# A change to a kernel

A Trainium2 kernel in Tile. Each change is traced through the code before it is run; then its result is given, and at the end why.

## The inputs

From the reference program:

~~~python
D_MODEL = 1024
BATCH = 1
SEQ = 128
DEPTH = 2
DEC_BATCH = 1
DEC_SEQ = 1024
PAST_LEN = 128
GRID_W = 64
N_ADA = 6
D_FF = 4 * D_MODEL
EPS = 1e-6
NEG_INF = -1e30
Q_BLOCK = 128
ROPE_THETA = 10000.0
POOL_WIDTH = D_MODEL // 2
POOL_WINDOWS = (2, 4, 8, 16)
N_POOL_GROUPS = len(POOL_WINDOWS)
POOL_GROUP = POOL_WIDTH // N_POOL_GROUPS
MLA_HEADS = 8
MLA_NOPE = 64
MLA_ROPE = 32
MLA_QK = MLA_NOPE + MLA_ROPE
MLA_V = 64
Q_LORA = 256
KV_LORA = 128
SPLIT0 = (POOL_WIDTH, POOL_WIDTH + Q_LORA, POOL_WIDTH + Q_LORA + KV_LORA)
IN0_WIDTH = POOL_WIDTH + Q_LORA + KV_LORA + MLA_ROPE
OUT0_WIDTH = POOL_WIDTH + MLA_HEADS * MLA_V
NA_HEADS = 16
NA_HEAD_DIM = D_MODEL // NA_HEADS
NA_KH = 8
NA_KW = 16
kernel_name = "hybrid_pool_mla_natten_diffusion_step"
~~~

The reference program's inputs, by name, type and shape:

~~~text
x_prompt: float32 [1, 128, 1024]
x_sample: float32 [1, 1024, 1024]
cache_l0_mla_ckv: float32 [1, 128, 128]
cache_l0_mla_krope: float32 [1, 128, 32]
cache_l1_na_k: float32 [1, 128, 16, 64]
cache_l1_na_v: float32 [1, 128, 16, 64]
c: float32 [1, 1024]
c_ctx: float32 [1024]
w_ada_l0: float32 [1024, 6144]
b_ada_l0: float32 [6144]
norm_mix_l0: float32 [1024]
norm_mlp_l0: float32 [1024]
w_mlp1_l0: float32 [1024, 4096]
w_mlp2_l0: float32 [4096, 1024]
w_in_l0: float32 [1024, 928]
q_lora_norm_l0: float32 [256]
kv_lora_norm_l0: float32 [128]
w_q_up_l0: float32 [256, 768]
w_kv_up_l0: float32 [128, 1024]
mla_q_norm_l0: float32 [96]
mla_k_norm_l0: float32 [96]
w_pool_l0: float32 [4, 128, 128]
pool_scale_l0: float32 [512]
w_out_l0: float32 [1024, 1024]
w_ada_l1: float32 [1024, 6144]
b_ada_l1: float32 [6144]
norm_mix_l1: float32 [1024]
norm_mlp_l1: float32 [1024]
w_mlp1_l1: float32 [1024, 4096]
w_mlp2_l1: float32 [4096, 1024]
w_in_l1: float32 [1024, 3072]
na_q_norm_l1: float32 [64]
na_k_norm_l1: float32 [64]
rel_bias_l1: float32 [16, 15, 31]
w_out_l1: float32 [1024, 1024]
~~~

## The kernel

This version passes the check below. Parts that the changes do not touch are left out, as marked.

~~~python
import math
from itertools import islice
from contextlib import ExitStack
import numpy as np
import concourse.bass as bass
import concourse.tile as tile
from concourse import mybir
from concourse._compat import with_exitstack
F32 = mybir.dt.float32
F32R = mybir.dt.float32r
AF = mybir.ActivationFunctionType
ALU = mybir.AluOpType
AX = mybir.AxisListType
PSUM = bass.MemoryType.PSUM
P = 128
D = 1024
KD = 8
SEQ = 128
NS = 1024
TOK = NS + SEQ
CH = 384
NCH = 3
HC = 288
EPS = 1e-6
FF = 4096
NSLOT = 36
NOSYNC = mybir.DependencyInfo(mybir.DependencyClass.NoSync, mybir.DependencyReason.DATA)
LAG = 4
OPV = (0, 2, 4)
SE = (1, 1, 1, 1)
HV = 0
VE = (1, 1)
LE = (0, 1, 1, 0, 1, 1, 1, 1)
XS, PSH, OW, OA, OB = (11, 11, 12, 12, 13, 13, 14, 14), (14, 14, 15, 15), 10, 8, 6
NBG = 6
NEARLY = 2
GRID = 64
ROWS = NS // GRID
ROPE_THETA = 10000.0
NA_SCALE = 0.125
NEG = -1e30
ORDER = np.arange(NS).reshape(ROWS, 8, 8).transpose(1, 0, 2).reshape(-1)
def chunk_parts(ch, w=CH):
    a, b = ch * w, (ch + 1) * w
    out = []
    if a < NS:
        out.append((a, min(b, NS), 0))
    if b > NS:
        out.append((max(a, NS), b, 1))
    return out
class Slots:
    def __init__(self, pool, n):
        self.pool, self.freed, self.clock = pool, {i: -1 for i in range(n)}, 0
        self.owner = {}
    def alloc(self, name, dt=F32):
        self.clock += 1
        i = min(self.freed, key=lambda s: (self.freed[s], s))
        del self.freed[i]
        t = self.pool.tile([P, TOK], dt, tag=f"s{i}", name=f"{name}_{self.clock}")
        self.owner[id(t)] = (i, t)
        return t
    def free_ap(self, ap):
        for key, (i, t) in list(self.owner.items()):
            if t.tensor is ap.tensor:
                self.free(t)
    def free(self, *tiles):
        for t in tiles:
            self.clock += 1
            i, _ = self.owner.pop(id(t))
            self.freed[i] = self.clock
VEC = {}
_n = 0
for _name, _w in [("bada0", 48), ("bada1", 48), ("nmix0", 8), ("nmlp0", 8), ("nmix1", 8), ("nmlp1", 8),
                  ("qln", 2), ("kln", 1), ("qn_nope", 1), ("qn_rope", 1), ("qn_swap", 1),
                  ("kn_nope", 1), ("kn_rope", 1), ("kn_swap", 1), ("pscale", 4), ("naq", 1), ("nak", 1), ("cond", 16)]:
    VEC[_name] = (_n, _w)
    _n += _w
NVEC = _n
@with_exitstack
def hybrid_kernel(ctx: ExitStack, tc: tile.TileContext, I, O, stop=99, dbg=None):
    nc = tc.nc
    dbg = dbg or {}
    cst = ctx.enter_context(tc.tile_pool(name="cst", bufs=1))
    wpool = ctx.enter_context(tc.tile_pool(name="wpool", bufs=1))
    spool = ctx.enter_context(tc.tile_pool(name="spool", bufs=1))
    tpool = ctx.enter_context(tc.tile_pool(name="tpool", bufs=5))
    psum = ctx.enter_context(tc.tile_pool(name="psum", bufs=1, space=PSUM))
    dpool = ctx.enter_context(tc.tile_pool(name="dpool", bufs=1, space=bass.MemoryType.DRAM))
    S = Slots(spool, NSLOT)
    nc.scalar.preload_act_table_set("natural_log_exp_and_others")
    def T(name, dt=F32):
        return tpool.tile([P, 512], dt, tag="t", name=name)
    def PS(name, tag="pa"):
        return psum.tile([P, 512], F32, tag=tag, name=name, bufs={"pa": 3, "pb": 3, "pc": 2}[tag])
    def DR(name, shape, dt=F32R):
        return dpool.tile(shape, dt, tag=name, name=name)
    def dma(out, in_):
        nc.sync.dma_start(out.bitcast(F32) if out.dtype == F32R else out,
                          in_.bitcast(F32) if in_.dtype == F32R else in_)
    def run(g):
        for _ in g:
            pass
    def chain(*gs):
        for g in gs:
            yield from g
    mxi = []
    def after(i, j):
        tc.add_manual_dep(i.ins, j.ins.name, NOSYNC, reason="order")
        return i
    def weave(*gs):
        gs = [[g, n, 0] for g, n in gs]
        while gs:
            g = min(gs, key=lambda e: (e[2] + 1) / e[1])
            g[2] += 1
            try:
                next(g[0])
            except StopIteration:
                gs.remove(g)
    vec = cst.tile([P, NVEC], F32, name="vec")
    ones = cst.tile([P, P], F32, name="ones")
    ident = cst.tile([P, P], F32, name="ident")
    identr = cst.tile([P, P], F32R, name="identr")
    sel8 = cst.tile([P, 6, 8], F32, name="sel8")
    sel8r = cst.tile([P, 6, 8], F32R, name="sel8r")
    ecnt = cst.tile([P, 4, 16], F32, name="ecnt")
    trash = cst.tile([P, 512], mybir.dt.bfloat16, name="trash")
    def V(name, k=0):
        o = VEC[name][0] + k
        return vec[:, o:o + 1]
    def W(tag, name=None):
        return wpool.tile([P, 1024], F32 if tag == "wr" else F32R, tag=tag, name=name or tag, bufs=3 if tag == "wr" else 4)
    def wsplit(src, e=1):
        r = W("wr")
        dma(r, src)
        hi, lo = W("wh"), W("wl")
        nc.scalar.copy(hi, r)
        (nc.gpsimd if e else nc.vector).tensor_sub(lo, r, hi)
        return hi, lo
    def wtile(w, n=8, width=P):
        return [(w[0][:, k * width:(k + 1) * width], w[1][:, k * width:(k + 1) * width]) for k in range(n)]
    dma(vec, I["vec"])
    dma(ones, I["ones"])
    dma(ident, I["ident"])
    sil = cst.tile([P, 2 * KD], F32, name="sil")
    se, sl = cst.tile([P, 2 * KD], F32, name="se"), cst.tile([P, 2 * KD], F32, name="sl")
    cc = vec[:, VEC["cond"][0]:VEC["cond"][0] + 2 * KD]
    nc.scalar.activation(se, cc, AF.Exp, scale=-1.0)
    nc.vector.tensor_scalar_add(se, se, 1.0)
    nc.vector.reciprocal(sl, se)
    nc.vector.tensor_mul(sil, cc, sl)
    silu_d = DR("silud", [KD, 2, P], F32)
    silu = []
    def silu_load():
        silu[:] = [S.alloc(f"silu{i}") for i in range(2)]
        for i in range(2):
            dma(silu[i][:, :D].rearrange("p (k f) -> p k f", k=KD), silu_d[:, i, :].partition_broadcast(P))
    def free_silu():
        S.free(*silu)
        yield
    ada = [cst.tile([P, 48, 2], F32, name=f"ada{i}") for i in range(2)]
    def ada_gen(layer, fs):
        rs = [S.alloc("wada") for _ in range(2)]
        for f in fs:
            r = rs[f % 2]
            dma(r[:, :D], I["wada1"][f] if layer else I["wada0t"][f - 16])
            for i in range(2):
                a = ada[layer][:, f, i:i + 1]
                for q in range(2):
                    nc.vector.tensor_tensor_reduce(trash, r[:, q * 512:q * 512 + 512],
                                                   silu[i][:, q * 512:q * 512 + 512], scale=1.0,
                                                   scalar=a if q else 0.0, op0=ALU.mult, op1=ALU.add, accum_out=a)
                    yield
            if f % 8 == 7:
                ada_bias(layer, f // 8, ada[layer][:, f - 7:f + 1, :])
        S.free(*rs)
    def ada_bias(layer, part, src):
        a = ada[layer][:, 8 * part:8 * part + 8, :]
        b0 = VEC[f"bada{layer}"][0] + 8 * part
        nc.vector.tensor_add(a, src, vec[:, b0:b0 + 8].unsqueeze(2).to_broadcast([P, 8, 2]))
        if part in (1, 4):
            n0 = VEC[("nmix" if part == 1 else "nmlp") + str(layer)][0]
            nb = vec[:, n0:n0 + 8].unsqueeze(2).to_broadcast([P, 8, 2])
            nc.vector.scalar_tensor_tensor(a, a, 1.0, nb, op0=ALU.add, op1=ALU.mult)
    def ada_mat(part):
        ps = [PS("ps_a", "pc") for _ in range(2)]
        for k in range(KD):
# ... lines 187 to 191 left out
            S.free(r)
            yield
        row = S.alloc("arow")
        for q in range(2):
# ... lines 196 to 200 left out
        ada_bias(0, part, pt[:, 0:16].rearrange("p (k i) -> p k i", i=2))
        yield
    bg = []
    def background(n=1):
        for _ in range(n):
            while bg:
                try:
                    next(bg[0])
                    break
                except StopIteration:
                    bg.pop(0)
    def adav(layer, which, k, i):
        return ada[layer][:, which * 8 + k, i:i + 1]
    def rsqrt(v, y0, t):
        nc.scalar.activation(t, v, AF.Ln)
        nc.scalar.activation(y0, t, AF.Exp, scale=-0.5)
        nc.vector.tensor_mul(t, y0, y0)
        nc.vector.scalar_tensor_tensor(t, v, -0.5, t, op0=ALU.mult, op1=ALU.mult)
        nc.vector.scalar_tensor_tensor(y0, t, 1.5, y0, op0=ALU.add, op1=ALU.mult)
    def norm_stats(x, ch, w=CH):
        cs = slice(ch * w, ch * w + w)
        nt = S.alloc("nt")
        a, b, y = (nt[:, i * w:i * w + w] for i in range(3))
        for k in range(KD):
            eng, t = (nc.vector, a) if k % 2 == 0 else (nc.gpsimd, b)
            if k < 2:
                nc.scalar.activation(t, x[k][:, cs], AF.Square)
            else:
                u = T("sq")[:, :w]
                nc.scalar.activation(u, x[k][:, cs], AF.Square)
                eng.tensor_add(t, t, u)
        nc.vector.tensor_add(a, a, b)
        ps = PS("ps_n", "pb")[:, :w]
        nc.tensor.matmul(ps, ones, a, start=True, stop=True)
        nc.vector.tensor_scalar(a, ps, 1.0 / D, EPS, op0=ALU.mult, op1=ALU.add)
        rsqrt(a, y, b)
        return nt, y
    def norm_apply(x, hh, hl, ch, layer, which, stats, width=CH):
# ... lines 239 to 260 left out
    def quad_apply(x, ch, layer, stats):
        c0 = ch * HC
        nt, y = stats
        q = [S.alloc("hq") for _ in range(2)]
        for k in range(KD):
            for a, b, i in chunk_parts(ch, HC):
                g, sh = adav(layer, 4, k, i), adav(layer, 3, k, i)
                o = k % 4 * HC + a - c0
                t = q[k // 4][:, o:o + b - a]
                nc.vector.scalar_tensor_tensor(t, x[k][:, a:b], g, y[:, a - c0:b - c0], op0=ALU.mult, op1=ALU.mult)
                nc.scalar.activation(t, t, AF.Identity, bias=sh)
        S.free(nt)
        return q
    def alloc_h():
        return [S.alloc(f"hh{k}", F32R) for k in range(KD)], [S.alloc(f"hl{k}", F32R) for k in range(KD)]
    def square_sum(ps8, t, src, start, stop):
        n = src.shape[1]
        sq, hi, lo = T("sqf")[:, :n], T("sqh", F32R)[:, :n], T("sql", F32R)[:, :n]
        nc.scalar.activation(hi, src, AF.Square)
        nc.scalar.activation(sq, src, AF.Square)
        nc.vector.tensor_sub(lo, sq, hi)
        nc.tensor.matmul(ps8, sel8r[:, t, :], hi, start=start, stop=False)
        nc.tensor.matmul(ps8, sel8r[:, t, :], lo, start=False, stop=stop)
    def mm3(ps, ws, hs, c0, c1):
        n = len(ws)
        for k in range(n):
            wh, wl = ws[k]
            hh, hl = hs[k]
            nc.tensor.matmul(ps, wh, hl[:, c0:c1], start=k == 0, stop=False)
            nc.tensor.matmul(ps, wl, hh[:, c0:c1], start=False, stop=False)
            nc.tensor.matmul(ps, wh, hh[:, c0:c1], start=False, stop=k == n - 1)
    def residual(x, m, ch, ps, layer, which):
        for a, b, i in chunk_parts(ch):
            g = adav(layer, 3 * which + 2, m, i)
            nc.vector.scalar_tensor_tensor(x[m][:, a:b], ps[:, a - ch * CH:b - ch * CH], g, x[m][:, a:b],
                                           op0=ALU.mult, op1=ALU.add)
    NB = FF // 256
    def operand(src, n):
        hi, lo = S.alloc("bh", F32R), S.alloc("bl", F32R)
        if n % 3 == 2:
            nc.vector.tensor_copy(hi, src)
        else:
            nc.scalar.copy(hi, src)
        (nc.vector if n in OPV else nc.gpsimd).tensor_sub(lo, src, hi)
        return hi, lo
    def operands(left, right):
        b11, b21, b12, b22 = *left, *right
        t1, t2 = S.alloc("t1"), S.alloc("t2")
        nc.vector.tensor_sub(t1, b12, b11)
        o = {1: operand(b11, 0)}
        S.free(b11)
        nc.vector.tensor_sub(t2, b22, t1)
        o[2] = operand(b21, 1)
        o[6] = operand(t2, 2)
        nc.vector.tensor_sub(b12, b22, b12)
        o[7] = operand(b12, 3)
        S.free(b12)
        o[5] = operand(t1, 4)
        S.free(t1)
        nc.vector.tensor_sub(b21, b21, t2)
        S.free(t2)
        o[4] = operand(b21, 5)
        S.free(b21)
        o[3] = operand(b22, 6)
        S.free(b22)
        return o
    def mlp(x, ops, layer, tail):
        def wpair(j):
            r1, r2 = W("wr"), W("wr")
# ... lines 330 to 340 left out
            def split(i, c, src, *ps):
                h, l = hs[i][:, c], ls[i][:, c]
                nc.scalar.copy(h, src)
                e[LE[min(ps)]].tensor_sub(l, src, h)
                for n, p in enumerate(ps):
                    u = slice(n * 512, n * 512 + 512)
                    r[p] = (h[:, u], l[:, u])
# ... lines 348 to 354 left out
            return r
        def first(j, ops):
            w = wpair(j)
            u, scr = S.alloc("u"), S.alloc("scr")
            p1, u2, u4, p7 = (scr[:, i * HC:i * HC + HC] for i in range(4))
            c11, c12, c21, c22 = (u[:, i * HC:i * HC + HC] for i in range(4))
            def product(p):
                wh, wl = w[p]
                hh, hl = ops[p]
                ps = PS("ps1")[:, :HC]
                for k in range(4):
                    a, b = slice(k * P, k * P + P), slice(k * HC, k * HC + HC)
                    nc.tensor.matmul(ps, wh[:, a], hl[:, b], start=k == 0, stop=False)
                    nc.tensor.matmul(ps, wl[:, a], hh[:, b], start=False, stop=False)
                    nc.tensor.matmul(ps, wh[:, a], hh[:, b], start=False, stop=k == 3)
                return ps
# ... lines 371 to 386 left out
        def w2(j):
            return [wsplit(I[f"w2_{layer}"][j + kk * NB], VE[kk]) for kk in (0, 1)]
        def second_half(grp, hid, ws, c):
            for m in range(KD):
                second_tile(grp, hid, ws, m, c)
# ... lines 392 to 407 left out
        def second(grp, j, hid):
            ws = w2(j)
            for m in range(KD):
                for c in range(2):
                    second_tile(grp, hid, ws, m, c)
            S.free(*hid)
        for grp in range(2):
            prev = first(0, ops)
            for j in range(NB - 1):
                if grp == 0 and j == NB - 3:
                    background(10 ** 6)
                    qs = [quad_apply(x, ch, layer, norm_stats(x, ch, HC)) for ch in (2, 3)]
                nxt = first(j + 1, ops)
                if j == NB - 2:
                    background(10 ** 6)
                    S.free(*[t for p in ops.values() for t in p])
                    if grp == 0:
                        ops = operands(*qs)
                    else:
                        tail(0)
# ... lines 428 to 440 left out
    def load_x(ch):
        for k in range(KD):
            dma(x[k][:, ch * CH:ch * CH + CH], I["xT"][k][:, ch * CH:ch * CH + CH])
    load_x(0)
    stats = [norm_stats(x, 0)]
    run(ada_mat(1))
    run(ada_mat(0))
    ws = [wtile(wsplit(I["win0"][4 + g])) for g in range(4)]
    hh, hl = alloc_h()
    norm_apply(x, hh, hl, 0, 0, 0, stats[0])
    for ch in range(1, NCH):
# ... lines 452 to 473 left out
    def by_block(nat):
        return nat.rearrange("p (r i c) -> p i r c", i=8, c=8)
    for ch in range(NCH):
        c0 = ch * CH
        for g in range(4):
            ps = PS("ps_i")[:, :CH]
            mm3(ps, ws[g], hs, c0, c0 + CH)
            for a, b, i in chunk_parts(ch):
# ... lines 482 to 484 left out
                else:
                    nc.scalar.copy(by_block(ain[g][:, 8:8 + NS])[:, a // P:b // P],
                                   src.rearrange("p (i r c) -> p i r c", r=ROWS, c=8))
    silu_load()
    bg.append(ada_gen(0, range(16, 16 + 8 * NEARLY)))
    def window(a, b, c, g, n, e):
        w, L = 2 << g, n + 16
# ... lines 492 to 504 left out
    def pool_gen():
        for g in range(4):
            b, c = S.alloc("wb"), S.alloc("wc")
            cur, sc = window(ain[g], b, c, g, NS, nc.gpsimd)
            yield
            pl = S.alloc("pooled")
            pooled.append(pl)
# ... lines 512 to 517 left out
            S.free(b, c, ain[g])
            yield
        S.free(aip)
    rkv, kraw = S.alloc("rkv"), S.alloc("kraw")
# ... lines 522 to 543 left out
    for m in (2, 3, 0, 1):
        w = wtile(wsplit(I["win0"][m]))
        for ch in range(NCH):
# ... lines 547 to 561 left out
            background(NBG)
    run(pg)
    dma(O["ckv"], rkv[:, NS:])
    dma(O["krope"], kraw[0:32, NS:])
# ... lines 566 to 595 left out
    def head_rstd(ps8, dim, cs, nt, r, rows=slice(0, 8)):
        n = cs.stop - cs.start
        v, y, t = (nt[rows, i * CH:i * CH + n] for i in range(3))
        nc.vector.tensor_scalar(v, ps8, 1.0 / dim, EPS, op0=ALU.mult, op1=ALU.add)
        rsqrt(v, y, t)
        nc.vector.tensor_copy(r[0][rows, cs], y)
        nc.vector.tensor_sub(r[1][rows, cs], y, r[0][rows, cs])
    def bcast(ps, t, r, cs, rows=slice(0, 8)):
        nc.tensor.matmul(ps, bc8[rows, t, :], r[0][rows, cs], start=True, stop=False)
        nc.tensor.matmul(ps, bc8[rows, t, :], r[1][rows, cs], start=False, stop=True)
    pp = [S.alloc(f"pp{i}") for i in range(2)]
    def split_store(raw, ncols, dst, i):
        hi, lo = S.alloc("fh", F32R), raw.bitcast(F32R)
        c = slice(0, ncols)
        nc.scalar.copy(hi[:, c], raw[:, c])
        nc.gpsimd.tensor_sub(lo[:, c], raw[:, c], hi[:, c])
        dma(dst[0][i], hi[:, c])
        dma(dst[1][i], lo[:, c])
        S.free(hi)
    wkf = S.alloc("wkf")[:, :1024]
    dma(wkf, I["wkvup"])
    wk = wsplit(I["wkvup"])
    wq = [wsplit(I["wqup"][k]) for k in range(2)]
    tk = [S.alloc(f"tk{t}") for t in range(4)]
    nt = S.alloc("nt")
    rk8, rk8c = (S.alloc("rkh", F32R), S.alloc("rkl", F32R)), (bcs[:, 768:768 + P], bcs[:, 768 + P:1024])
    for ch in range(NCH + 1):
        cache = ch == NCH
        n = P if cache else CH
        cs = slice(0, P) if cache else slice(ch * CH, ch * CH + CH)
        ps8 = PS("ps8", "pb")[0:8, :n]
        for t in range(4):
            ps = PS("ps_k")[:, :n]
            if cache:
                nc.tensor.matmul(ps, wkf[:, t * P:t * P + P], ckvc, start=True, stop=True)
                nc.scalar.copy(tkc[:, t * P:t * P + P], ps)
            else:
                mm3(ps, [(wk[0][:, t * P:t * P + P], wk[1][:, t * P:t * P + P])], [ckv], ch * CH, ch * CH + CH)
                nc.scalar.copy(tk[t][:, cs], ps)
            sq = T("sqk")[:, :n]
            nc.scalar.activation(sq, ps, AF.Square)
            nc.tensor.matmul(ps8, sel8[:, t, :], sq, start=t == 0, stop=False)
        nc.tensor.matmul(ps8, ones[0:32, 0:8], ksc if cache else ksq[0:32, cs], start=False, stop=True)
        head_rstd(ps8, 96, cs, nt, rk8c if cache else rk8)
    S.free(ksq)
    tq = [S.alloc(f"tq{t}") for t in range(6)]
    qrows = slice(32, 40)
    def query_chunk(ch):
        c0 = ch * CH
        cs = slice(c0, c0 + CH)
        ps8 = PS("ps8", "pb")[qrows, :CH]
        for t in range(8):
            ps = PS("ps_q")[:, :CH]
            mm3(ps, [(w[0][:, t * P:t * P + P], w[1][:, t * P:t * P + P]) for w in wq], qlat, c0, c0 + CH)
            if t < 6:
                sq = T("sqq")[:, :CH]
                nc.scalar.activation(sq, ps, AF.Square)
                nc.tensor.matmul(ps8, sel8[:, t, :], sq, start=t == 0, stop=t == 5)
                nc.scalar.copy(tq[t][:, cs], ps)
            if 4 <= t < 6:
                nc.vector.scalar_tensor_tensor(tq[t][:, cs], tq[t][:, cs], V("qn_rope"), rc[:, cs],
                                               op0=ALU.mult, op1=ALU.mult)
            elif t >= 6:
                sw = T("sw")[:, :CH]
                nc.vector.scalar_tensor_tensor(sw, ps, V("qn_swap"), rs[:, cs], op0=ALU.mult, op1=ALU.mult)
                nc.vector.tensor_add(tq[t - 2][:, cs], tq[t - 2][:, cs], sw)
        head_rstd(ps8, 96, cs, nt, rk8, qrows)
    def key_tile(t):
        raw = tk[t] if t < 4 else S.alloc("kro")
        for ch in range(NCH):
            ps = PS("ps_b", "pb")[:, :CH]
            bcast(ps, t, rk8, slice(ch * CH, ch * CH + CH))
            for a, b, i in chunk_parts(ch):
                o = pp[1][:, t * P:t * P + P] if i else raw[:, a:b]
                pp_ = ps[:, a - ch * CH:b - ch * CH]
                if t < 4:
                    nc.vector.scalar_tensor_tensor(o, raw[:, a:b], V("kn_nope"), pp_, op0=ALU.mult, op1=ALU.mult)
                else:
                    nc.vector.tensor_mul(o, krr[:, a:b], pp_)
        ps = PS("ps_b", "pb")[:, :P]
        bcast(ps, t, rk8c, slice(0, P))
        if t < 4:
            nc.vector.scalar_tensor_tensor(raw[:, NS:], tkc[:, t * P:t * P + P], V("kn_nope"), ps, op0=ALU.mult, op1=ALU.mult)
        else:
            nc.vector.tensor_mul(raw[:, NS:], kr4c, ps)
        split_store(raw, TOK, kd_n if t < 4 else kd_r, t if t < 4 else t - 4)
        S.free(raw)
    def query_tile(t):
        raw = tq[t]
        for ch in range(NCH):
            ps = PS("ps_b", "pb")[:, :CH]
            bcast(ps, t, rk8, slice(ch * CH, ch * CH + CH), qrows)
            for a, b, i in chunk_parts(ch):
                o = pp[0][:, t * P:t * P + P] if i else raw[:, a:b]
                pp_ = ps[:, a - ch * CH:b - ch * CH]
                if t < 4:
                    nc.vector.scalar_tensor_tensor(o, raw[:, a:b], V("qn_nope"), pp_, op0=ALU.mult, op1=ALU.mult)
                else:
                    nc.vector.tensor_mul(o, raw[:, a:b], pp_)
        split_store(raw, NS, qd_n if t < 4 else qd_r, t if t < 4 else t - 4)
        S.free(raw)
    for ch in range(NCH):
        query_chunk(ch)
    S.free(*[t for p in qlat for t in p], rc, rs, nt)
    for t in (4, 0):
        key_tile(t)
        query_tile(t)
    for t in (5, 1, 2, 3):
        key_tile(t)
        query_tile(t)
    S.free(krr, *rk8, bcs)
    vp = S.alloc("vp")
    def value_gen():
        for tt in range(10):
            ps = PS("ps_v")
            if tt < 9:
                ck = slice(tt * P, tt * P + P)
                nc.tensor.matmul(ps, ckv[0][:, ck], wk[1][:, 512:], start=True, stop=False)
                nc.tensor.matmul(ps, ckv[1][:, ck], wk[0][:, 512:], start=False, stop=False)
                nc.tensor.matmul(ps, ckv[0][:, ck], wk[0][:, 512:], start=False, stop=True)
            else:
                nc.tensor.matmul(ps, ckvc, wkf[:, 512:], start=True, stop=True)
            if tt == 8:
                nc.scalar.copy(vp[:, :512], ps)
            else:
                vs = S.alloc("vst", F32R)
                split_values(vs[:, :D], ps)
                dma(vd0[min(tt, 8)], vs[:, :D])
                S.free(vs)
            yield
        S.free(*ckv, small)
        S.free_ap(wkf)
    def mix_gen():
        wp = wsplit(I["wpool"])
        for g in range(4):
            mx = pooled[g]
            ph, pl = S.alloc("ph", F32R), S.alloc("pl", F32R)
            nc.scalar.copy(ph, mx)
            nc.gpsimd.tensor_sub(pl, mx, ph)
            for ch in range(NCH):
                ps = PS("ps_p")[:, :CH]
                mm3(ps, [(wp[0][:, g * P:g * P + P], wp[1][:, g * P:g * P + P])], [(ph, pl)], ch * CH, ch * CH + CH)
                nc.scalar.activation(mx[:, ch * CH:ch * CH + CH], ps, AF.Copy, scale=V("pscale", g))
                yield
            S.free(ph, pl)
    def wout_chunk(layer, half, q):
        w = wsplit(I[f"wout{layer}"][half, q])
        return [[(w[0][:, (m * 4 + k) * P:(m * 4 + k + 1) * P], w[1][:, (m * 4 + k) * P:(m * 4 + k + 1) * P])
                 for k in range(4)] for m in range(2)]
    def out_first(layer, acts):
        for q in range(4):
            ws = wout_chunk(layer, 0, q)
            for mi in range(2):
                for ch in range(NCH):
                    ps = PS("ps_o")[:, :CH]
                    mm3(ps, ws[mi], acts, ch * CH, ch * CH + CH)
                    residual(x, 2 * q + mi, ch, ps, layer, 0)
                    yield
    def out_second(layer, acts):
        ws = [wout_chunk(layer, 1, q) for q in range(4)]
        st, qs = {}, []
        for ch in range(4):
            for m in range(KD):
                ps = PS("ps_o", ("pa", "pc")[m % 2])[:, :HC]
                mm3(ps, ws[m // 2][m % 2], acts, ch * HC, ch * HC + HC)
                for a, b, i in chunk_parts(ch, HC):
                    nc.vector.scalar_tensor_tensor(x[m][:, a:b], ps[:, a - ch * HC:b - ch * HC], adav(layer, 2, m, i),
                                                   x[m][:, a:b], op0=ALU.mult, op1=ALU.add)
            if ch < 2:
                st[ch] = norm_stats(x, ch, HC)
            if 0 < ch < 3:
                qs.append(quad_apply(x, ch - 1, layer, st[ch - 1]))
        ops = operands(*qs)
        free_acts(acts)
        return ops
    def split_acts(ops):
        acts = []
        for o in ops:
            a = (S.alloc("oh", F32R), S.alloc("ol", F32R))
            acts.append(a)
            nc.vector.tensor_copy(a[0], o)
            nc.vector.tensor_sub(a[1], o, a[0])
            S.free(o)
        return acts
    def free_acts(acts):
        for a in acts:
            S.free(*a)
    def prompt_softmax(ps, nh, scale, w, o):
        st = w[:, 1024 + o // 8:1024 + o // 8 + 16]
        mx, den = st[:, 0:nh], st[:, 8:8 + nh]
        nc.vector.reduce_max(mx, ps[:, :nh * P].rearrange("p (h k) -> p h k", h=nh), axis=AX.X)
        nc.vector.tensor_scalar_mul(mx, mx, -scale)
        pe, pts = w[:, o:o + nh * P], w[:, 512 + o:512 + o + nh * P]
        for i in range(nh):
            nc.scalar.activation(pe[:, i * P:i * P + P], ps[:, i * P:i * P + P], AF.Exp, scale=scale,
                                 bias=mx[:, i:i + 1], accum_out=den[:, i:i + 1])
        nc.vector.reciprocal(den, den)
        p3 = pe.rearrange("p (h k) -> p h k", h=nh)
        nc.vector.tensor_mul(p3, p3, den.unsqueeze(2).to_broadcast([P, nh, P]))
        yield
        pt = PS("ps_t")
        for i in range(nh):
            nc.tensor.transpose(pt[:, i * P:i * P + P], pe[:, i * P:i * P + P], ident)
        nc.scalar.copy(pts, pt[:, :nh * P])
        yield
    oat = S.alloc("oat")
    def context_gen0():
        ctxqk = []
        for i in range(2):
            d = DR(f"ctxqk{i}", [P, 6, P], F32)
            dma(d, pp[i][:, :768].rearrange("p (t c) -> p t c", t=6))
            S.free(pp[i])
            t = S.alloc("ctxqk")[:, :1024].rearrange("p (h c) -> p h c", h=8)
            for a in range(2):
                dma(t[0:64].rearrange("p (t a) c -> p t a c", a=2)[:, :, a, :], d[64 * a:64 * a + 64, 0:4, :])
            for a in range(4):
                dma(t[64:96].rearrange("p (r i) c -> p r i c", i=4)[:, :, a, :], d[32 * a:32 * a + 32, 4:6, :])
            ctxqk.append(t)
        yield
        w = S.alloc("ctxw")
        for r in range(2):
            ps = PS("ps_s")
            for i in range(4):
                h = 4 * r + i
                nc.tensor.matmul(ps[:, i * P:i * P + P], ctxqk[0][0:96, h], ctxqk[1][0:96, h], start=True, stop=True)
            yield from prompt_softmax(ps, 4, 96 ** -0.5, w, 0)
            pts = w[:, 512:1024]
            po = PS("ps_po")
            for i in range(4):
                h = 4 * r + i
                nc.tensor.matmul(po[64 * (h % 2):64 * (h % 2) + 64, (i // 2) * P:(i // 2) * P + P],
                                 vp[:, 64 * h:64 * h + 64], pts[:, i * P:i * P + P], start=True, stop=True)
            nc.scalar.copy(oat[:, r * 256:r * 256 + 256], po[:, :256])
            yield
        S.free(vp, w)
        for t in ctxqk:
            S.free_ap(t)
    onest = S.alloc("ones")
    nc.gpsimd.memset(onest[0:1], 1.0)
    onesr = DR("onesr", [1, TOK])
    dma(onesr, onest[0:1].bitcast(F32R))
    S.free(onest)
    mrow = [DR(f"mrow{i}", [8, P]) for i in range(2)]
    scale0 = 96 ** -0.5
    def load_qk(h):
        qh, kh = S.alloc("qh", F32R), S.alloc("kh", F32R)
        n0, r0 = 64 * (h % 2), 32 * (h % 4)
        dma(qh[0:64, :NS], qd_n[0][h // 2, n0:n0 + 64, :])
        dma(qh[64:96, :NS], qd_r[0][h // 4, r0:r0 + 32, :])
        dma(kh[0:64, :], kd_n[0][h // 2, n0:n0 + 64, :])
        dma(kh[64:96, :], kd_r[0][h // 4, r0:r0 + 32, :])
        dma(kh[96:97, :], onesr)
        return qh, kh
    def load_rest(h):
        ql, kl, v = (S.alloc(n, F32R) for n in ("ql", "kl", "v"))
        n0, r0 = 64 * (h % 2), 32 * (h % 4)
        dma(ql[0:64, :NS], qd_n[1][h // 2, n0:n0 + 64, :])
        dma(ql[64:96, :NS], qd_r[1][h // 4, r0:r0 + 32, :])
        dma(kl[0:64, :], kd_n[1][h // 2, n0:n0 + 64, :])
        dma(kl[64:96, :], kd_r[1][h // 4, r0:r0 + 32, :])
        load_v(vd0, h, v)
        return ql, kl, v
    def load_v(vd, h, v):
        dma(v.rearrange("p (t f) -> p t f", t=9), vd[:, :, P * h:P * h + P].rearrange("t p f -> p t f"))
    def split_values(o, src):
        s4 = src.rearrange("p (g e f) -> p g e f", e=2, f=64)
        o4 = o.rearrange("p (g e f) -> p g e f", e=4, f=64)
        hi, lo = o4[:, :, 0:4:3], o4[:, :, 1:3]
        nc.scalar.copy(hi, s4)
        nc.vector.tensor_sub(lo, s4, hi)
    def put_max(st, row, dst, d):
        m = st[:, 32:40]
        if len(row.shape) > 2:
            nc.vector.reduce_max(m, row, axis=AX.X, negate=True)
        else:
            nc.vector.tensor_scalar_mul(m, row, -1.0)
        pt = PS("ps_mt", "pb")[0:8, 0:P]
        nc.tensor.transpose(pt, m, ident)
        r = cst.tile([P, P], F32R, tag="row", name="row")
        nc.scalar.copy(r[0:8, 0:P], pt)
        dma(d, r[0:8, 0:P])
        if dst is not None:
            dma(dst, d.rearrange("a b -> (a b)").unsqueeze(0))
    def max_units(h, qk):
        qh, kh = qk
        st = cst.tile([P, 64], F32, tag="stat", name="stat", bufs=2)
        part = st[:, 0:24].rearrange("p (a b) -> p a b", a=8)
        for qt in range(8):
            for ch in range(NCH):
                ps = PS("ps_m", "pb")[:, :CH]
                mxi.append(nc.tensor.matmul(ps, qh[0:96, qt * P:qt * P + P], kh[0:96, ch * CH:ch * CH + CH], start=True, stop=True))
                nc.vector.reduce_max(part[:, qt, ch:ch + 1], ps, axis=AX.X)
                yield
        put_max(st, part, qh[96:97, :NS], mrow[h % 2])
        yield
    def recip_pair(opair, den):
        y = S.alloc("ry")
        c = slice(0, NS)
        nc.scalar.activation(y[:, c], den[:, c], AF.Ln)
        nc.scalar.activation(y[:, c], y[:, c], AF.Exp, scale=-1.0)
        nc.gpsimd.tensor_mul(den[:, c], den[:, c], y[:, c])
        nc.vector.scalar_tensor_tensor(den[:, c], den[:, c], 2.0, y[:, c], op0=ALU.subtract, op1=ALU.mult)
        nc.vector.scalar_tensor_tensor(opair[:, c], opair[:, c], -1.0, den[:, c], op0=ALU.mult, op1=ALU.mult)
        S.free(y, den)
    deferred = []
    def later(n=1):
        for _ in range(n):
            if deferred:
                deferred.pop(0)()
    def finish_half(par, half, po, ac, opair, den, last, store=None, ac_slot=True):
        qs = slice(half * 512, half * 512 + 512)
        a = T("pva")
        nc.scalar.copy(a[par:par + 64], po[64 - par:128 - par])
        nc.vector.tensor_add(opair[par:par + 64, qs], po[par:par + 64], a[par:par + 64])
        def sums():
            pd = PS("ps_d")
            nc.tensor.matmul(pd[par:par + 64], ones[:, 0:64], ac[:, qs], start=True, stop=True)
            nc.scalar.copy(den[par:par + 64, qs], pd[par:par + 64])
            if half and ac_slot:
                S.free(ac)
            if last:
                recip_pair(opair, den)
                if store is not None:
                    dma(store, opair[:, :NS])
                    S.free(opair)
        deferred.append(sums)
    def attend_units(h, qk, rest, opair, den):
        (qh, kh), (ql, kl, vv) = qk, rest
        v = vv.rearrange("p (t f) -> p t f", t=9)
        ac = S.alloc("ac")
        held = None
        for half in range(2):
            qs = slice(half * 512, half * 512 + 512)
            po = PS("ps_pv", "pc")
            for kt in range(9):
                if held is None:
                    held, n = (S.alloc("p"), S.alloc("phi", F32R), S.alloc("plo", F32R)), 0
                u = slice(512 * n, 512 * n + 512)
                ks = slice(kt * P, kt * P + P)
                ps = PS("ps_st")
                st = nc.tensor.matmul(ps, kl[0:96, ks], qh[0:96, qs], start=True, stop=False)
                if len(mxi) >= LAG:
                    after(st, mxi[-LAG])
                nc.tensor.matmul(ps, kh[0:96, ks], ql[0:96, qs], start=False, stop=False)
                nc.tensor.matmul(ps, kh[0:97, ks], qh[0:97, qs], start=False, stop=True)
                p_ = ac[:, qs] if kt == 0 else held[0][:, u]
                h_, l_ = held[1][:, u], held[2][:, u]
                nc.scalar.activation(h_, ps, AF.Exp, scale=scale0)
                nc.scalar.activation(p_, ps, AF.Exp, scale=scale0)
                nc.vector.tensor_sub(l_, p_, h_)
                if kt:
                    nc.gpsimd.tensor_add(ac[:, qs], ac[:, qs], p_)
                nc.tensor.matmul(po, v[:, kt, :], h_, start=kt == 0, stop=False)
                nc.tensor.matmul(po, v[:, kt, :], l_, start=False, stop=kt == 8)
                n += 1
                if n == 2:
                    S.free(*held)
                    held = None
                if kt == 6:
                    later()
                yield
            finish_half(64 * (h % 2), half, po, ac, opair, den, half and h % 2)
        yield
    background(10 ** 6)
    S.free(*silu)
    qks = {0: load_qk(0), 1: load_qk(1)}
    weave((chain(max_units(0, qks[0]), max_units(1, qks[1])), 50), (chain(value_gen(), context_gen0()), 17),
          (mix_gen(), 13))
    rest = load_rest(0)
    opairs = []
    for h in range(8):
        if h % 2 == 0:
            op, den = S.alloc(f"o{h}"), S.alloc("den")
            opairs.append(op)
            nc.vector.tensor_copy(op[:, NS:], oat[:, (h // 2) * P:(h // 2) * P + P])
        gs = [(attend_units(h, qks[h], rest, op, den), 19)]
        if h < 7:
            nrest = load_rest(h + 1)
        if h < 6:
            qks[h + 2] = load_qk(h + 2)
            gs.append((max_units(h + 2, qks[h + 2]), 27))
        weave(*gs)
        S.free(*qks[h], *rest)
        rest = nrest
    later(2)
    S.free(oat)
    x = [S.alloc(f"x{k}") for k in range(KD)]
    for k in range(KD):
        dma(x[k], I["xT"][k])
    silu_load()
    run(ada_gen(0, range(16 + 8 * NEARLY, 40)))
    S.free(*silu)
    acts = split_acts(pooled)
    run(out_first(0, acts))
    free_acts(acts)
    acts = split_acts(opairs)
    ops = out_second(0, acts)
    xd = DR("xd", [KD, P, TOK], F32)
    silu_load()
    run(ada_gen(0, range(40, 48)))
    bg.append(chain(ada_gen(1, range(24)), free_silu()))
    raws = []
    st, h = {}, []
    def tail0(ch):
        if ch == -1:
            silu_load()
            bg.append(chain(ada_gen(1, range(24, 48)), free_silu()))
            return
        if ch == 0:
            raws.append([S.alloc("nr") for _ in range(4)])
            h.extend(alloc_h())
        st[ch] = norm_stats(x, ch, HC)
        if ch:
            norm_apply(x, *h, ch - 1, 1, 0, st[ch - 1], HC)
        if ch == 3:
            norm_apply(x, *h, ch, 1, 0, st[ch], HC)
    mlp(x, ops, 0, tail0)
    hh, hl = h
    for k in range(KD):
        dma(xd[k], x[k])
    S.free(*x)
    hs = list(zip(hh, hl))
    qd = [DR(f"qd1{i}", [8, P, NS]) for i in range(2)]
    kd = [DR(f"kd1{i}", [8, P, TOK]) for i in range(2)]
    vd = DR("vd1", [9, P, 2 * D])
    nc.vector.tensor_scalar_mul(V("naq"), V("naq"), NA_SCALE)
    bcf = S.alloc("bcf")
    dma(bcf[0:8, :768], I["bc8"])
    bcs = S.alloc("bcs", F32R)
    nc.scalar.copy(bcs[0:8, :768], bcf[0:8, :768])
    bc8 = bcs[:, :768].rearrange("p (t f) -> p t f", t=6)
    S.free(bcf)
    pq, pk, pv = S.alloc("pq"), S.alloc("pk"), S.alloc("pv")
    r, vr = S.alloc("ctx"), S.alloc("ctxv")
    dma(r[:, :D], I["k_cache"])
    dma(vr[:, :D], I["v_cache"])
    hi, lo = S.alloc("ctxh", F32R), S.alloc("ctxl", F32R)
    nc.scalar.copy(hi[:, :D], r[:, :D])
    nc.gpsimd.tensor_sub(lo[:, :D], r[:, :D], hi[:, :D])
    for t, d in ((hi, kd[0]), (lo, kd[1])):
        dma(d[:, :, :P].rearrange("a p c -> p a c"), t[:, :D].rearrange("p (a c) -> p a c", a=8))
    S.free(r, hi, lo)
    for i in range(2):
        vs = S.alloc("vst", F32R)
        split_values(vs[:, :D], vr[:, i * 512:i * 512 + 512])
        dma(vd[8][:, i * D:i * D + D], vs[:, :D])
        S.free(vs)
    S.free(vr)
    raws.append([S.alloc("nr") for _ in range(4)])
    nts, fhs = [S.alloc("nt") for _ in range(2)], [S.alloc("fh", F32R) for _ in range(2)]
    r8s = [(S.alloc("r8h", F32R), S.alloc("r8l", F32R)) for _ in range(2)]
    for g in range(4):
        raw, r8 = raws[g % 2], r8s[g % 2]
        pairs = (2 * g, 2 * g + 1, 2 * g, 2 * g + 1)
        order = [(t, ch) for t in range(4) for ch in range(NCH)]
        if g == 0:
            order.sort(key=lambda e: e[1])
        ws = {}
        for t, ch in order:
            if t not in ws:
                ws[t] = wtile(wsplit(I["win1"][t // 2 * 8 + pairs[t]]))
            c0 = ch * CH
            ps = PS("ps_n1")[:, :CH]
            mm3(ps, ws[t], hs, c0, c0 + CH)
            nc.scalar.copy(raw[t][:, c0:c0 + CH], ps)
        for ch in range(NCH):
            cs = slice(ch * CH, ch * CH + CH)
            ps8 = PS("ps8", "pb")[0:8, :CH]
            for t in range(4):
                square_sum(ps8, t, raw[t][:, cs], t == 0, t == 3)
            head_rstd(ps8, 64, cs, nts[(NCH * g + ch) % 2], r8)
        for ch in range(NCH):
            for t in range(4):
                wn = "naq" if t < 2 else "nak"
                pp_ = pq if t < 2 else pk
                ps = PS("ps_b", "pb")[:, :CH]
                bcast(ps, t, r8, slice(ch * CH, ch * CH + CH))
                for a, b, i in chunk_parts(ch):
                    o = pp_[:, pairs[t] * P:pairs[t] * P + P] if i else raw[t][:, a:b]
                    nc.vector.scalar_tensor_tensor(o, raw[t][:, a:b], V(wn), ps[:, a - ch * CH:b - ch * CH],
                                                   op0=ALU.mult, op1=ALU.mult)
        for t in range(4):
            hi, lo = fhs[t % 2], raw[t].bitcast(F32R)
            nc.scalar.copy(hi[:, :NS], raw[t][:, :NS])
            nc.gpsimd.tensor_sub(lo[:, :NS], raw[t][:, :NS], hi[:, :NS])
            dst, o = (qd, 0) if t < 2 else (kd, P)
            dma(dst[0][pairs[t], :, o:o + NS], hi[:, :NS])
            dma(dst[1][pairs[t], :, o:o + NS], lo[:, :NS])
        if g == 2:
            S.free(*raw, *r8)
    S.free(bcs, *nts, *fhs, *r8s[1], *raws[1])
    def load_na(h):
        kk, qq, ta = S.alloc("kk", F32R), S.alloc("qq", F32R), S.alloc("ta")
        p, n0 = h // 2, 64 * (h % 2)
        rows = slice(n0, n0 + 64)
        dma(kk[0:64], kd[0][p, rows])
        dma(qq[0:64, :NS], qd[0][p, rows])
        dma(ta[:, :1024], I["bias_q"][h])
        dma(kk[64:128], kd[1][p, rows])
        dma(qq[64:128, :NS], qd[0][p, rows])
        return kk, qq, ta
    def load_na_rest(h):
        k2, q2, v, tb = S.alloc("k2", F32R), W("wh", "q2"), S.alloc("nv", F32R), W("wr", "tb")
        p, n0 = h // 2, 64 * (h % 2)
        rows = slice(n0, n0 + 64)
        dma(k2[0:64], kd[0][p, rows])
        dma(k2[64:65], onesr)
        dma(q2[0:64, :NS], qd[1][p, rows])
        dma(q2[64:65, :NS], mrow1[h].rearrange("a b -> (a b)").unsqueeze(0))
        dma(tb[:, :640], I["bias_k"][h])
        load_v(vd, h, v)
        th, tl = W("wl", "tbh"), S.alloc("tbl", F32R)
        nc.scalar.copy(th[:, :640], tb[:, :640])
        nc.gpsimd.tensor_sub(tl[:, :640], tb[:, :640], th[:, :640])
        return k2, q2, v, th, tl
    mrow1 = [DR(f"mrow1{i}", [8, P]) for i in range(16)]
    od = DR("od", [8, P, TOK], F32)
    def na_max(h, tl):
        kk, qq, ta = tl
        st = cst.tile([P, 64], F32, tag="stat", name="stat", bufs=2)
        part = st[:, 0:8]
        for b in range(8):
            ps = PS("ps_m", "pb")
            qs = qq[0:64, b * P:b * P + P]
            nxt = kk[0:64].rearrange("p (a k) -> p a k", k=P)[:, 0:min(b + 2, 8) + 1:min(b + 2, 8)]
            nc.tensor.matmul(ps[:, 0:256], qs, kk[0:64, b * P:b * P + 256], start=True, stop=True)
            nc.tensor.matmul(ps[:, 256:512].rearrange("p (a k) -> p a k", k=P), qs, nxt, start=True, stop=True)
            o, c0, c1 = (512, 128, 512) if b == 0 else (512, 0, 384) if b == 7 else (0, 0, 512)
            nc.vector.tensor_tensor_reduce(trash[:, c0:c1], ps[:, c0:c1], ta[:, o + c0:o + c1], op0=ALU.add, op1=ALU.max,
                                           scale=1.0, scalar=-3e38, accum_out=part[:, b:b + 1])
            yield
        put_max(st, part, None, mrow1[h])
        S.free(ta)
        yield
    def na_units(h, tl, rest, opair, den):
        (kk, qq, _), (k2, q2, v, th, tlo) = tl, rest
        par = 64 * (h % 2)
        v3 = v.rearrange("p (t f) -> p t f", t=9)
        ac, chb, clb = W("wr", "ac"), W("wh", "chb"), W("wl", "clb")
        po = [None, None]
        def scores(ps, ks, qs, tabs):
            nc.tensor.matmul(ps, kk[:, ks], qq[:, qs], start=True, stop=False)
            for u, w, c in tabs:
                for t in (th, tlo):
                    nc.tensor.matmul(ps[:, u:w], identr, t[:, c:c + w - u], start=False, stop=False)
            nc.tensor.matmul(ps, k2[0:65, ks], q2[0:65, qs], start=False, stop=True)
        def close_half(half):
            nc.tensor.matmul(po[half], v3[:, 8, :], clb[:, half * 512:half * 512 + 512], start=False, stop=True)
            finish_half(par, half, po[half], ac, opair, den, half and h % 2, od[h // 2][:, :NS] if h < 14 else None, False)
        def ctx_unit(half):
            qs = slice(half * 512, half * 512 + 512)
            ps = PS("ps_st")
            scores(ps, slice(0, P), qs, [])
            nc.scalar.activation(chb[:, qs], ps, AF.Exp)
            nc.scalar.activation(ac[:, qs], ps, AF.Exp)
            nc.vector.tensor_sub(clb[:, qs], ac[:, qs], chb[:, qs])
            po[half] = PS("ps_pv", "pc")
            nc.tensor.matmul(po[half], v3[:, 8, :], chb[:, qs], start=True, stop=False)
        ctx_unit(0)
        yield
        held = None
        for i in range(8):
            if i == 3:
                ctx_unit(1)
                yield
            if held is None:
                held, cnt = (S.alloc("p"), S.alloc("phi", F32R), S.alloc("plo", F32R)), 0
# ... lines 1163 to 1186 left out
            if i in (2, 7):
                later()
            yield
        close_half(1)
        yield
    def value_gen1():
        for qt in range(4):
            ws = [wsplit(I["wv1"][qt, i]) for i in range(2)]
            fs = slice(qt * 256, qt * 256 + 256)
            for tt in range(9):
# ... lines 1197 to 1205 left out
                else:
# ... lines 1207 to 1210 left out
                    if tt % 2:
                        dma(vd[tt - 1:tt + 1, :, qt * 512:qt * 512 + 512].rearrange("t p f -> p t f"),
                            vs[:, :D].rearrange("p (t f) -> p t f", t=2))
                        S.free(vs)
                yield
    tls = {0: load_na(0), 1: load_na(1)}
    weave((value_gen1(), 36), (chain(na_max(0, tls[0]), na_max(1, tls[1])), 18))
# ... lines 1218 to 1222 left out
    def context_gen1():
        for g in range(4):
            w = S.alloc("ctxw")
            for par in range(2):
                ps = PS("ps_s")
                rows = slice(64 * par, 64 * par + 64)
                for i in range(2):
                    c = slice((2 * g + i) * P, (2 * g + i) * P + P)
                    nc.tensor.matmul(ps[:, i * P:i * P + P], pq[rows, c], pk[rows, c], start=True, stop=True)
                yield from prompt_softmax(ps, 2, 1.0, w, 256 * par)
            po = PS("ps_po")
            for i in range(2):
# ... lines 1235 to 1240 left out
            nc.scalar.copy(oct_[:, g * 256:g * 256 + 256], po[:, :256])
            yield
        dma(od[:, :, NS:].rearrange("a p c -> p a c"), oct_[:, :D].rearrange("p (a c) -> p a c", a=8))
        S.free(pq, pk, pv, oct_)
# ... lines 1245 to 1247 left out
    for h in range(16):
# ... lines 1249 to 1269 left out
        if h == 15:
            acts = split_acts(pairs)
            of = out_first(1, acts)
            gs.append((chain(iter([None] * OW), islice(of, OA)), OW + OA))
        weave(*gs)
        S.free(*tls[h][:2], rest[0], rest[2], rest[4])
        rest = nrest
    run(islice(of, OB))
    later(2)
    pairs = [S.alloc("op") for _ in range(3)]
    for p in range(3):
        dma(pairs[p], od[4 + p])
    run(of)
    free_acts(acts)
    acts = split_acts(pairs + opairs[7:])
    ops = out_second(1, acts)
    if stop == 4:
        for k in range(KD):
            dma(dbg["x"][k], x[k])
        return
    def tail1(ch):
        for c in {-1: (0, 1), 2: (2,), 3: (3,)}.get(ch, ()):
            cs = slice(c * HC, c * HC + HC)
            for k in range(KD):
                dma(O["y"][k][:, cs], x[k][:, cs])
    mlp(x, ops, 1, tail1)
def tile_w(w, cols=None):
    k, m = w.shape
    return np.ascontiguousarray(w.reshape(k // P, P, m // P, P).transpose(2, 1, 0, 3)).reshape(m // P, P, k)
def layout(a):
# ... lines 1300 to 1303 left out
    def put(name, v):
        o, w = VEC[name]
        vec[:, o:o + w] = v
# ... lines 1307 to 1339 left out
    for n, v in (("qn", qn), ("kn", kn)):
        put(n + "_nope", np.tile(v[:64], 2)[:, None])
        put(n + "_rope", np.tile(v[64:], 4)[:, None])
        put(n + "_swap", np.tile(v[64:][swap], 4)[:, None])
# ... lines 1344 to 1346 left out
    put("naq", np.tile(np.asarray(a["na_q_norm_l1"]), 2)[:, None])
    put("nak", np.tile(np.asarray(a["na_k_norm_l1"]), 2)[:, None])
    r["ckv_cache"] = np.ascontiguousarray(np.asarray(a["cache_l0_mla_ckv"])[0].T)
    r["krope_cache"] = np.tile(np.asarray(a["cache_l0_mla_krope"])[0].T, (4, 1))
# ... lines 1351 to 1363 left out
    r["rope_c"] = np.tile(rc, (4, 1)).astype(np.float32)
    r["rope_s"] = np.tile(rs, (4, 1)).astype(np.float32)
# ... lines 1366 to 1379 left out
    def block(e, edge):
        d = kc + 8 * e - qc
        ok = rowok if edge else rowok & (d >= -8) & (d < 8)
        v = rb[:, np.clip(kr - qr + 7, 0, 14), np.clip(d + 15, 0, 30)]
        return np.where(ok[None], v, np.float32(NEG)).reshape(-1, P, P)
# ... lines 1385 to 1388 left out
    r["ecnt"] = np.tile(e.astype(np.float32)[None], (P, 1, 1))
    return r
OUTS = {"y": (KD, P, TOK), "ckv": (P, SEQ), "krope": (32, SEQ), "k": (P, D), "v": (SEQ, D)}
def kernel(**inputs):
    import concourse.bacc as bacc
    from concourse.bass_utils import run_bass_kernel_spmd
    arrays = layout({k: np.asarray(v) for k, v in inputs.items()})
    nc = bacc.Bacc("TRN2", target_bir_lowering=False, num_devices=1, dynamic_dma_scratch_size=1024)
    I, O = {}, {}
    for k, v in arrays.items():
        I[k] = nc.dram_tensor(f"in_{k}", v.shape, mybir.dt.from_np(v.dtype), kind="ExternalInput").ap()
    for k, s in OUTS.items():
        O[k] = nc.dram_tensor(f"out_{k}", s, F32, kind="ExternalOutput").ap()
# ... lines 1402 to 1414 left out
~~~

## The check

Each version is built for the chip and then run in the instruction-level simulator with its race detector on. The run must end, and the outputs must be finite and agree with the reference within bounds. A version can fail by a data race, a semaphore race, a deadlock, NaN or inf, wrong values, a read of memory that it has not written, or a refusal by the build. The simulator fills memory that was never written with NaN and refuses most reads of bytes that still belong to an earlier tile. Tile gives a tile its slot at its first write; tiles of one tag take their slots in the order in which the code first writes them, while other ready work may be reordered; a deadlock over slots is found when the kernel is built. The race detector takes semaphore waits and drains, with what follows from them, as order. Queue order serves between TensorE's matmuls and transposes, except in the row-tile case below; on another engine it does not order a compute instruction's write after an earlier compute instruction's read, whatever the distance. It also counts as data races, when nothing orders them, two engines on one PSUM bank and 32-partition quadrant, reads included; two matmuls from different row tiles of one tiling mode into one bank and quadrant; and two Pool instructions in which different Q7 cores both read or both write the same 16 partitions, the cores being counted from each operand's start partition. A wait on an engine's compute instruction covers its earlier compute instructions. Most reads of SBUF or PSUM bytes last written under another tensor's name are refused, padding included.

## Change 1, to the kernel above

~~~diff
--- before.py
+++ after.py
@@ -29,7 +29,7 @@
 OPV = (0, 2, 4)
 SE = (1, 1, 1, 1)
 HV = 0
-VE = (1, 1)
+VE = (1, 0)
 LE = (0, 1, 1, 0, 1, 1, 1, 1)
 XS, PSH, OW, OA, OB = (11, 11, 12, 12, 13, 13, 14, 14), (14, 14, 15, 15), 10, 8, 6
 NBG = 6
@@ -751,7 +751,7 @@
                     mm3(ps, ws[mi], acts, ch * CH, ch * CH + CH)
                     residual(x, 2 * q + mi, ch, ps, layer, 0)
                     yield
-    def out_second(layer, acts):
+    def out_second(layer, acts, aside=()):
         ws = [wout_chunk(layer, 1, q) for q in range(4)]
         st, qs = {}, []
         for ch in range(4):
@@ -763,6 +763,8 @@
                                                    x[m][:, a:b], op0=ALU.mult, op1=ALU.add)
             if ch < 2:
                 st[ch] = norm_stats(x, ch, HC)
+            if ch == 0:
+                run(aside)
             if 0 < ch < 3:
                 qs.append(quad_apply(x, ch - 1, layer, st[ch - 1]))
         ops = operands(*qs)
@@ -979,20 +981,21 @@
         rest = nrest
     later(2)
     S.free(oat)
+    def ada_late():
+        silu_load()
+        yield from ada_gen(0, range(16 + 8 * NEARLY, 48))
+        S.free(*silu)
     x = [S.alloc(f"x{k}") for k in range(KD)]
     for k in range(KD):
         dma(x[k], I["xT"][k])
-    silu_load()
-    run(ada_gen(0, range(16 + 8 * NEARLY, 40)))
-    S.free(*silu)
     acts = split_acts(pooled)
     run(out_first(0, acts))
     free_acts(acts)
     acts = split_acts(opairs)
-    ops = out_second(0, acts)
+    ops = out_second(0, acts, ada_late())
     xd = DR("xd", [KD, P, TOK], F32)
     silu_load()
-    run(ada_gen(0, range(40, 48)))
+    pass
     bg.append(chain(ada_gen(1, range(24)), free_silu()))
     raws = []
     st, h = {}, []
~~~

### Trace

**Step 1. The hunks in order.**
- `VE = (1, 0)`: in `w2`, the `wsplit` with `kk = 1` makes `lo` on VectorE instead of GpSimd. It touches tags `wr`, `wh`, `wl`.
- `out_second(layer, acts, aside=())`: a new argument.
- `if ch == 0: run(aside)`: placed after `norm_stats(x, 0, HC)` and before the `quad_apply` line.
- `ada_late()`: a generator doing `silu_load`, `ada_gen(0, range(32, 48))` and `S.free(*silu)`. It touches spool slots, `trash` and `ada[0]` columns 32..47.
- The block before `split_acts(pooled)` (load, f = 32..39, free) is removed.
- `ops = out_second(0, acts, ada_late())`.
- The run for f = 40..47 becomes `pass`. The `silu_load()` above it stays.

**Step 2. Is the VectorE subtract legal, and is its operand written?** With `e = 0` the line is `nc.vector.tensor_sub(lo, r, hi)`. Here `r` is F32 [128, 1024] from `W("wr")`, while `hi` and `lo` are F32R. All three are in SBUF and start at partition 0. The rule about two SBUF inputs in different quadrants, which the Trainium skill gives on its VectorE page, is therefore not touched. `operand` already issues the same form on VectorE for n = 0, 2, 4 (F32 minus F32R into F32R). `hi` is written in full by `nc.scalar.copy(hi, r)` and `r` in full by the DMA, both under the same names. The bytes read are therefore initialised. The values are an fp32 difference on either engine.

**Step 3. Do the `w` tags lose an order by the engine change?** `w2` calls `wsplit` twice. Each call takes one `wr` (3 buffers), one `wh` and one `wl` (4 buffers). Allocation order and first-write order are unchanged; only the writer of `lo` in the second call differs. Readers are the matmuls through the `lo` tile, and Tile records the write on whichever engine made it. The next writer of that `wl` buffer waits for the release, which depends on all accessors. GpSimd's `lo` from `kk = 0` and VectorE's `lo` from `kk = 1` are different buffers. No manual dependency names the moved instruction: `after` is called only on matmuls in `attend_units`.

**Step 4. Is the generator run at the right moment?** `ada_late()` in the call only builds a generator, so `silu_load` does not run there. At ch = 0 in `out_second`, `run(aside)` exhausts it. For layer 1 the default `()` is iterated zero times. `run` is defined at the top of the kernel function, so the closure resolves. At ch = 1, 2, 3 the condition is false and nothing runs twice.

**Step 5. Which ada parts are read before they are written?** With `NEARLY = 2` the early background makes f = 16..31, which is parts 2 and 3. By `background(10 ** 6)` before attention it is exhausted. The late run makes f = 32..47, parts 4 and 5.
- `out_first(0, ...)` calls `residual(..., 0)`, which reads `3 * 0 + 2`, part 2: written.
- `out_second` at ch = 0 reads `adav(layer, 2, m, i)`: written.
- `quad_apply` reads parts 4 and 3. Its first call comes at ch = 1 as `quad_apply(x, 0, layer, st[0])`. The aside ended at ch = 0, so part 4 (f = 32..39, columns 32..39) precedes it in code order, bias included: f = 39 gives `f % 8 == 7` and `ada_bias(0, 4, ...)`, with the `part in (1, 4)` branch using `nmlp0`.
- The second call, at ch = 2, reads the same columns.
- The MLP gate is part 5. The readers in `second_tile` are left out, but all of `mlp` comes after `out_second`, and f = 47 closes part 5 inside the aside.

**Step 6. The loop of `ada_gen(0, range(32, 48))`.** First trip: f = 32, `r = rs[0]`, DMA of `I["wada0t"][16]`. Four reductions follow: for i = 0 and 1, q = 0 with `scalar=0.0`, then q = 1 with `scalar=a`. So `a` is written before it is read. Middle trip: f = 40 reuses `rs[0]`, last filled at f = 38; Tile orders the new DMA after VectorE's reads by its access history. Last trip: f = 47, `rs[1]`, index 31, which the old f = 47 also used. `r[:, :D]` is written in full and the reads cover 0..511 and 512..1023. `trash` has only VectorE writers here, and Tile tracks the repeated writes and the dependence through `a`.

**Step 7. Who writes `silu` now, and is it freed exactly once per load?** The first load is freed after `background(10 ** 6)` before attention. `ada_late` replaces the list with `silu[:] = [...]`, loads columns 0..1023 from `silu_d`, and frees after the last reduction. After `out_second`, the kept `silu_load()` allocates two fresh tiles. Those serve `bg`'s `ada_gen(1, range(24))` and are freed by `free_silu`. `owner.pop` therefore always finds its key. Had that kept load been dropped, layer 1 would have read freed tiles, but the diff keeps it.

**Step 8. Are there enough slots?** Known holders at ch = 0 of `out_second` are x 8, acts 8 (four pairs, `opairs` freed inside `split_acts`) and `nt` 1. The aside adds 2 + 2, giving 21 of 36. `S.free(*rs)` and `S.free(*silu)` both happen before ch = 1. The later peak in `operands` has x 8, acts 8, up to 14 operand tiles and a few sources; it is as before because the aside holds nothing by then.

**Step 9. Can the shifted slot rotation make a cycle?** `alloc` picks the least recently freed slot, so layer 0's MLP and everything after get other slot numbers. A cycle needs a tile touched in code after its `S.free`. In the printed lines each free follows the last use:
- `quad_apply` frees `nt` after both its loops.
- `operands` frees `b11` after `t1` and `operand(b11, 0)`, and frees `t2` after the `b21` subtraction.
- `st[0]` stays held across the aside and is freed at ch = 1.

The parts of `first` and `mlp` left out are not judged. Deferred `sums` closures are drained by `later(2)` before this region.

**Step 10. Neighbours of the moved work.** The added instructions are DMAs on `nc.sync` and VectorE work; there is no PSUM access and no row tiling. Around them are VectorE's updates of `x` and `norm_stats` with GpSimd adds on `nt`, which share no bytes with `silu`, `wada` or `ada[0]` columns 32..47. ScalarE's `bias=sh` reads part 3, columns 24..31, which the aside does not write. The removed block took with it only the order it gave to part 4, and step 5 shows that order re-established.

**Step 11. Weighing.** No fault follows from the printed lines. The riskiest new access is `quad_apply`'s read of part 4 at ch = 1. It is closed by `if ch == 0: run(aside)` standing above it, which makes the read a tracked dependency. What remains uncertain is the new slot rotation through the unseen MLP lines. The forecast is that the version will pass.

Verdict before the run: it passes the check (chance of passing: 90 in 100).

### Result

The version passed the check.

## Why change 1 passed

A near version read memory that it had not written, or went out of bounds:

~~~text
RuntimeError: Attempt to read data for sbuf tensor ada0_92 (id: 17) accessed memory that's uninitialized
~~~

From that version to this one:

~~~diff
--- before.py
+++ after.py
@@ -34,5 +34,5 @@
 XS, PSH, OW, OA, OB = (11, 11, 12, 12, 13, 13, 14, 14), (14, 14, 15, 15), 10, 8, 6
 NBG = 6
-NEARLY = 3
+NEARLY = 2
 GRID = 64
 ROWS = NS // GRID
@@ -752,5 +752,5 @@
                     residual(x, 2 * q + mi, ch, ps, layer, 0)
                     yield
-    def out_second(layer, acts):
+    def out_second(layer, acts, aside=()):
         ws = [wout_chunk(layer, 1, q) for q in range(4)]
         st, qs = {}, []
@@ -764,4 +764,6 @@
             if ch < 2:
                 st[ch] = norm_stats(x, ch, HC)
+            if ch == 0:
+                run(aside)
             if 0 < ch < 3:
                 qs.append(quad_apply(x, ch - 1, layer, st[ch - 1]))
@@ -980,15 +982,16 @@
     later(2)
     S.free(oat)
+    def ada_late():
+        silu_load()
+        yield from ada_gen(0, range(16 + 8 * NEARLY, 48))
+        S.free(*silu)
     x = [S.alloc(f"x{k}") for k in range(KD)]
     for k in range(KD):
         dma(x[k], I["xT"][k])
-    silu_load()
-    pass
-    S.free(*silu)
     acts = split_acts(pooled)
     run(out_first(0, acts))
     free_acts(acts)
     acts = split_acts(opairs)
-    ops = out_second(0, acts)
+    ops = out_second(0, acts, ada_late())
     xd = DR("xd", [KD, P, TOK], F32)
     silu_load()
~~~

The change deletes the run that computed `ada_gen(0, range(40, 48))`, leaving `pass`, so the easiest break was MLP gate columns with no writer. `yield from ada_gen(0, range(16 + 8 * NEARLY, 48))` keeps them. With `NEARLY = 2` it covers f = 32..47, meeting the early `range(16, 16 + 8 * NEARLY)`, f = 16..31. `run(aside)` at ch = 0 exhausts it before the first `quad_apply`, at ch = 1, which reads parts 3 and 4, and before `mlp`.

The near version had `NEARLY = 3`, so its early run reached f = 39. Its late block was only `silu_load()`, `pass`, `S.free(*silu)`, and the later `pass` is common to both versions. No printed line wrote columns 40..47 of `ada[0]`, part 5. The message names `ada0_92` as uninitialized. The likely reader is the layer 0 MLP gate, since `residual` with `which` 1 would use part 5, but `second_tile` is left out and the message names no instruction.

The deciding rule comes from the checker's statement and the message: most reads of memory never written are refused, as the near version's read of `ada0_92` was. Behaviour of the near version on a chip is not run.

The trace in hindsight. The forecast was right. Step 5 decided it: parts 2 and 3 early, parts 4 and 5 in the aside, all before their readers. Recounting f = 32..47, index 16..31 and 21 slots confirms steps 5, 6 and 8. Step 5's part 5 reader rested on the left-out `second_tile`. Step 3's "`after` is called only on matmuls in `attend_units`" holds for printed lines; `na_units` is partly unseen. Step 9's "A cycle needs a tile touched in code after its `S.free`" is a guess at the builder's rule. The pass settles the slot rotation for build and simulator; it settles nothing about the chip.

To carry over. When precomputation of a table is split or moved between an early and a late generator, add up the ranges of every remaining run and check that each column read has a writer earlier in the code.
